# A change to a kernel

A Trainium2 kernel in raw Bass for eight cores. Each change is traced through the code before it is run; then its result is given, and at the end why.

## The inputs

From the reference program:

~~~python
D_MODEL = 1024
BATCH = 8
SEQ = 2048
DEPTH = 1
DEC_BATCH = 128
DEC_SEQ = 8
PAST_LEN = 16384
MIX_WIDTH = D_MODEL
A_HEADS = 4
A_HEAD_DIM = MIX_WIDTH // 2 // A_HEADS
A_WIDTH = A_HEADS * A_HEAD_DIM
B_HEADS = 4
B_HEAD_DIM = MIX_WIDTH // 2 // B_HEADS
B_WIDTH = B_HEADS * B_HEAD_DIM
IN_COLS = 4 * A_WIDTH + 4 * B_WIDTH
D_FF = ((-(-8 * D_MODEL // 3)) + 255) // 256 * 256
PLE_DIM = 256
CHUNK = 32
ROPE_BASE = 10000.0
NORM_EPS = 1e-5
DN_ALPHA = (2.0 * DEPTH) ** 0.25
DN_BETA = (8.0 * DEPTH) ** -0.25
def setup_inputs(seed: int = 0) -> dict:
    key = jax.random.key(seed)
    ks = jax.random.split(key, 24)
    nrm = lambda k, shape, scale: jax.random.normal(k, shape, jnp.float32) * scale
    return {
        "x_prompt": nrm(ks[0], (BATCH, SEQ, D_MODEL), 1.0),
        "x_sample": nrm(ks[1], (DEC_BATCH, DEC_SEQ, D_MODEL), 1.0),
        "p_prompt": nrm(ks[2], (DEPTH, BATCH, SEQ, PLE_DIM), 1.0),
        "p_sample": nrm(ks[3], (DEPTH, DEC_BATCH, DEC_SEQ, PLE_DIM), 1.0),
        "state_hgrn": nrm(ks[4], (DEPTH, DEC_BATCH, A_HEADS, A_HEAD_DIM, A_HEAD_DIM), 0.5),
        "state_ret": nrm(ks[5], (DEPTH, DEC_BATCH, B_HEADS, B_HEAD_DIM, B_HEAD_DIM), 0.5),
        "lb_logits": nrm(ks[6], (DEPTH + 1, A_WIDTH), 0.1),
        "w_in": nrm(ks[7], (DEPTH, D_MODEL, IN_COLS), D_MODEL ** -0.5),
        "a_norm_g": 1.0 + nrm(ks[8], (DEPTH, A_WIDTH), 0.01),
        "b_norm_g": 1.0 + nrm(ks[9], (DEPTH, B_WIDTH), 0.01),
        "b_norm_b": nrm(ks[10], (DEPTH, B_WIDTH), 0.01),
        "w_out": nrm(ks[11], (DEPTH, MIX_WIDTH, D_MODEL), DN_BETA * MIX_WIDTH ** -0.5),
        "ln1_g": 1.0 + nrm(ks[12], (DEPTH, D_MODEL), 0.01),
        "ln1_b": nrm(ks[13], (DEPTH, D_MODEL), 0.01),
        "w_ffn_gate": nrm(ks[14], (DEPTH, D_MODEL, D_FF), D_MODEL ** -0.5),
        "w_ffn_up": nrm(ks[15], (DEPTH, D_MODEL, D_FF), D_MODEL ** -0.5),
        "w_ffn_down": nrm(ks[16], (DEPTH, D_FF, D_MODEL), DN_BETA * D_FF ** -0.5),
        "ln2_g": 1.0 + nrm(ks[17], (DEPTH, D_MODEL), 0.01),
        "ln2_b": nrm(ks[18], (DEPTH, D_MODEL), 0.01),
        "w_ple_proj": nrm(ks[19], (DEPTH, PLE_DIM, D_MODEL), PLE_DIM ** -0.5),
        "w_ple_gate": nrm(ks[20], (DEPTH, D_MODEL, D_MODEL), D_MODEL ** -0.5),
        "b_ple_gate": nrm(ks[21], (DEPTH, D_MODEL), 0.01),
    }
~~~

## The kernel

This version passes the check below. Parts that the changes do not touch are left out, as marked.

~~~python
import collections
import contextlib
import math
import numpy as np
import concourse.bass as bass
import concourse.mybir as mybir
from concourse.bass_utils import run_bass_kernel_spmd
F32 = mybir.dt.float32
BF16 = mybir.dt.bfloat16
AF = mybir.ActivationFunctionType
ALU = mybir.AluOpType
NCORES = 8
D = 1024
DFF = 2816
NT = 17
NTOK = NT * 128
# ... lines 17 to 59 left out
SEMS = (
    "d_tab d_stg0 d_stg1 d_stg2 d_si0 d_si1 d_so0 d_so1 d_cs d_css d_kt0 d_kt1 d_kts d_nsp "
    "init0 init lbd oml consts cast_pool "
    "pe_pr ea ed pe_kv kvd pe_sc scd pe_o nrm pe_ms rln rs pe_ctr ob sq mix sbfA sbfB sta stb "
    "ln scan ex en qd kd sw rt rot lns scans exs els qs ks0 ktes kds s0b vm nrms "
# ... lines 65 to 71 stand in the diff
BTILES = [[0, 1, 2, 3], [4, 5, 6, 7], [8, 9, 10, 11], [12, 13, 14], [15, 16]]
NB = len(BTILES)
BTOK = [(b[0] * 128, len(b) * 128) for b in BTILES]
def n_chunks(G):
    return CHUNKS[G]
def weight_loads():
# ... lines 78 to 84 stand in the diff
    out += [(("wo", k), "pool") for k in range(8)]
    for G in range(NG):
        for part in ("wg", "wu"):
            out += [((part, G, kk), "pool") for kk in range(0, 8, 2)]
# ... lines 89 to 96 left out
SLOT, USES, BEFORE = [], [], []
for _n in range(len(LOADS)):
    _sl = _n % 2 if _n < MIXER_LOADS else (_n - MIXER_LOADS) % 3
    BEFORE.append(max([_k for _k in range(_n) if SLOT[_k] == _sl], default=None))
# ... lines 101 to 107 left out
def build():
    nc = bass.Bass("TRN2", target_bir_lowering=False, dynamic_dma_scratch_size=512)
    def din(name, shape, dt=F32):
        return nc.dram_tensor(name, list(shape), dt, kind="ExternalInput").ap()
    def dout(name, shape):
        return nc.dram_tensor(name, list(shape), F32, kind="ExternalOutput").ap()
# ... lines 114 to 130 left out
    def src_of(name):
        if name[0] == "x":
            return xT_d[name[1], name[2]], (2, 512)
        if name[0] == "w":
            _, p, grp, kk = name
# ... lines 136 to 153 left out
    with top:
        s = {n: top.enter_context(nc.semaphore(n)) for n in SEMS}
        def sbt(stack, name, shape, dt=F32):
            return stack.enter_context(nc.sbuf_tensor(name, list(shape), dt))
        ps = [top.enter_context(nc.psum_tensor("psb%d" % i, [128, 512], F32)) for i in range(8)]
        hT = sbt(top, "hT", [128, 8, NTOK], BF16)
# ... lines 160 to 164 left out
        def stage_in(e, name):
# ... lines 166 to 169 left out
            src = src_of(name)[0]
            dst = stage_view(name) if name[0] in ("wg", "wu", "wd") else stage[SLOT[n]][:, 0:math.prod(src.shape[1:])]
            e.dma_start(out=dst, in_=src).then_inc(s["d_stg%d" % SLOT[n]], 16)
        def stage_out(e, name, dst, factor=None):
            n = LOAD_NO[name]
            e.wait_ge(s["d_stg%d" % SLOT[n]], 16 * USES[n])
            if CAST_COUNT[name][0] == "act":
                e.activation(out=dst, in_=stage_view(name), func=AF.Copy).then_inc(s["cast_act"], 1)
            elif factor is not None:
                e.tensor_scalar(out=dst, in0=stage_view(name), scalar1=float(factor), scalar2=None, op0=ALU.mult).then_inc(
                    s["cast_" + CAST_COUNT[name][0]], 1)
            else:
                e.tensor_copy(out=dst, in_=stage_view(name)).then_inc(s["cast_" + CAST_COUNT[name][0]], 1)
# ... lines 183 to 185 left out
        phase_mixer(nc, s, ps, locals_of(
            hT=hT, stage=stage, sbt=sbt, tab_d=tab_d, sa_d=sa_d, sb_d=sb_d, nsa_s=nsa_s, nsb_s=nsb_s, nsa_p=nsa_p, nsb_p=nsb_p,
            cs_d=cs_d, css_d=css_d, stage_in=stage_in, stage_out=stage_out, wait_cast=wait_cast))
        phase_ffn(nc, s, ps, locals_of(
            hT=hT, stage=stage, sbt=sbt, x_ap=x_ap, y_ap=y_ap, pT_d=pT_d, ln1g=ln1g,
            ln1b=ln1b, ln2g=ln2g, ln2b=ln2b, bpg=bpg, stage_in=stage_in, stage_out=stage_out, wait_cast=wait_cast))
    return nc
# ... lines 193 to 229 stand in the diff
    return {w: n for n, w in enumerate(names)}
KVN = number(("kv", "skv"))
SCN = number(("sc", "ssc", "inter"))
ON = number(("o", "sintra", "smu"))
MSN = number(("ms", "sms"))
PN, EV = {}, {}
_na, _nd = 0, 0
for _j in range(8):
    for _u in range(16):
        _g = GROUPS[pass_of(_j)][_u // 4]
        _todo = [(_j, _g, _u % 4)] + ([(_j, _g, "s")] if _j in SAMPLE_IT and _u % 4 == 3 else [])
        for _p in _todo:
            PN[_p] = len(PN)
            if _g in "vk" or (_g == "q" and _j >= 4):
                _nd += 1
                EV[_p] = ("ed", _nd)
# ... lines 246 to 250 left out
def phase_mixer(nc, s, ps, g):
    hT, stage = g.hT, g.stage
    a1 = contextlib.ExitStack()
    with a1:
# ... lines 255 to 258 left out
        TH = g.sbt(a1, "TH", [128, 4, 512]); SQ = g.sbt(a1, "SQ", [128, 4, 512])
        LF = g.sbt(a1, "LF", [128, 2, 512]); EB = g.sbt(a1, "EB", [128, 2, 512])
        SG = g.sbt(a1, "SG", [128, 4, 512])
        qT = g.sbt(a1, "qT", [128, 4, 512], BF16); kT = g.sbt(a1, "kT", [128, 4, 512], BF16)
        ktok = g.sbt(a1, "ktok", [128, 4, 4, 128], BF16)
        V = [g.sbt(a1, "v%d" % i, [128, 4, 512], BF16) for i in range(2)]
# ... lines 265 to 267 left out
        ob = [g.sbt(a1, "ob%d" % i, [128, 512]) for i in range(2)]
        rs = [g.sbt(a1, "rs%d" % i, [128, 512]) for i in range(2)]
# ... lines 270 to 272 left out
        elast = g.sbt(a1, "elast", [128, 2, 4, 4]); elS = g.sbt(a1, "elS", [128, 4, 16])
        ca = g.sbt(a1, "ca", [128, 20])
# ... lines 275 to 280 stand in the diff
            return tab[:, o:o + w]
        def hs(h):
            return slice(h * 128, (h + 1) * 128)
        def h4(ap):
            return ap.rearrange("p (h t) -> p h t", h=4)
# ... lines 286 to 288 left out
        S0 = {"A": [wq[:, i * 2048:(i + 1) * 2048].bitcast(F32) for i in range(2)],
              "B": [thf[:, i * 1024:(i + 1) * 1024] for i in range(2)]}
# ... lines 291 to 299 left out
        csS = oS[:, 0:256].rearrange("p (a t) -> p a t", a=2)
# ... lines 301 to 303 left out
            return S0b[p].rearrange("p (j h v) -> p j h v", j=2, h=4)
        def wgt(j, grp):
# ... lines 306 to 311 stand in the diff
            return float(GAM[h] ** n)
        def sp(e):
            e.dma_start(out=tab[:], in_=g.tab_d).then_inc(s["d_tab"], 16)
            def s0_load(p, i):
                if i >= 2:
                    e.wait_ge(s["d_so%d" % (i % 2)], 16 * ((4 if p == "B" else 0) + i // 2))
                src = g.sa_d if p == "A" else g.sb_d
                e.dma_start(out=S0[p][i % 2], in_=src[i]).then_inc(s["d_si%d" % (i % 2)], 16)
            def s0_store(p, i):
                e.wait_ge(s["kvd"], KVN["skv", p, i, 1] + 1)
                dst = g.nsa_s if p == "A" else g.nsb_s
                e.dma_start(out=dst[i], in_=S0[p][i % 2]).then_inc(s["d_so%d" % (i % 2)], 16)
# ... lines 324 to 362 left out
        def pe(e):
            def product(p):
                j, grp, idx = p
                n = PN[p]
                bank = ps[n % 3]
# ... lines 368 to 377 left out
                t0 = (j % 4) * 512
                if grp == "v":
                    t0 = 2048 if idx == "s" else t0 + idx * 128
# ... lines 381 to 390 left out
            def kv(w):
# ... lines 392 to 394 left out
                sem, cnt = EV[j, "v", c]
# ... lines 396 to 401 left out
            def sc(w):
# ... lines 403 to 409 left out
                for c in range(4):
                    r = e.matmul(ps[3][:, hs(c)], lhsT=kT[:, h, hs(c)], rhs=qT[:, h, hs(c)], start=True, stop=True)
                r.then_inc(s["pe_sc"], 1)
            def out(w):
                _, j, h = w
                if ON[w] >= 2:
                    e.wait_ge(s["nrm"], ON[w] - 1)
                e.wait_ge(s["scd"], SCN["sc", j, h] + 1)
                e.wait_ge(s["sbf" + pass_of(j)], 4 * (j % 4) + 3)
                bank = o_bank(w)
                for c in range(4):
                    one = b_first(j, c)
                    r = e.matmul(bank[:, hs(c)], lhsT=V[j % 2][:, c, hs(h)], rhs=scm[:, h, hs(c)], start=(c == 0),
                                 stop=one, skip_group_check=True)
                    if not one:
                        r = e.matmul(bank[:, hs(c)], lhsT=Sbf[:, (4 * j + c) % 5, hs(h)], rhs=qT[:, h, hs(c)], start=False, stop=True,
                                     skip_group_check=True)
                r.then_inc(s["pe_o"], 1)
            def center(w):
# ... lines 429 to 435 stand in the diff
                p = w[1] if w[0] == "sms" else pass_of(w[1])
# ... lines 437 to 443 stand in the diff
                        for h in range(4):
                            r = e.matmul(ps[7][:, hs(h)].rearrange("p (j t) -> p j t", t=8), lhsT=onesb[:],
                                         rhs=epsb[:, 512 + 8 * h:520 + 8 * h][:, None, :].to_broadcast([128, 16, 8]),
                                         start=False, stop=True, skip_group_check=True)
                    else:
                        r = e.matmul(h4(ps[7][:]), lhsT=onesb[:], rhs=epsb[:, hs(w[2])][:, None, :].to_broadcast([128, 4, 128]),
                                     start=False, stop=True, skip_group_check=True)
                r.then_inc(s["pe_ms"], 1)
            def sample_scores(w):
                p = w[1]
                if p == "A":
# ... lines 455 to 458 left out
                for h in range(4):
                    r = e.matmul(ps[3][:, hs(h)], lhsT=kdS[p][:, h, :], rhs=qS[:, h, :], start=True, stop=True)
                r.then_inc(s["pe_sc"], 1)
            def sample_intra(w):
                p = w[1]
                if ON[w] >= 2:
                    e.wait_ge(s["nrm"], ON[w] - 1)
                e.wait_ge(s["scd"], SCN["ssc", p] + 1)
                bank = o_bank(w)
                for h in range(4):
                    r = e.matmul(bank[:, hs(h)], lhsT=vS[:, hs(h)], rhs=scmS[p][:, h, :], start=True, stop=True)
                r.then_inc(s["pe_o"], 1)
            def sample_inter(w):
                _, p, i = w
                e.wait_ge(s["s0b"], 8 * (p == "B") + i + 1)
                e.wait_ge(s["scd"], SCN[w])
                for h in range(4):
                    for jj in range(2):
                        o = h * 16 + jj * 8
                        r = e.matmul(ps[3][:, o:o + 8], lhsT=s0bv(p)[:, jj, h, :], rhs=qS[:, h, 16 * i + 8 * jj:16 * i + 8 * jj + 8],
                                     start=True, stop=True)
                r.then_inc(s["pe_sc"], 1)
            def sample_kv(w):
                _, p, i, q = w
                if i == 0:
                    e.wait_ge(s["d_kts"], 16 * (1 + (p == "B")))
                e.wait_ge(s["vm"], 16 * (p == "B") + 2 * i + 2)
# ... lines 486 to 491 left out
            def sample_mu(w):
                e.wait_ge(s["scd"], SCN["inter", "B", 7] + 1)
                e.wait_ge(s["nrm"], ON[w] - 1)
                e.matmul(o_bank(w)[:], lhsT=tc("ones"), rhs=oS[:], start=True, stop=True).then_inc(s["pe_o"], 1)
            e.wait_ge(s["d_tab"], 16)
            e.wait_ge(s["init"], 3)
            for it in range(9):
                for u in range(16):
                    if it < 8:
                        grp = GROUPS[pass_of(it)][u // 4]
# ... lines 502 to 525 left out
        def act(e):
            def prod_wait(p):
                e.wait_ge(s["pe_pr"], PN[p] + 1)
            def tanh_f(j, idx):
                prod_wait((j, "f", idx))
                if idx == "s":
                    dst = ob[0][:]
                else:
                    dst = TH[:, idx, :]
                    if j:
                        e.wait_ge(s["kd"], 4 * (j - 1) + idx + 1)
                e.activation(out=dst, in_=ps[PN[j, "f", idx] % 3][:], func=AF.Tanh, scale=0.5).then_inc(s["ea"], 1)
            def silu_q(j, idx):
                prod_wait((j, "q", idx))
                if idx == "s":
                    dst = ob[1][:]
                else:
                    dst = SQ[:, idx, :]
                    if j:
                        e.wait_ge(s["qd"], 4 * (j - 1) + idx + 1)
                e.activation(out=dst, in_=ps[PN[j, "q", idx] % 3][:], func=AF.Silu).then_inc(s["ea"], 1)
            def silu_g(j, idx):
                prod_wait((j, "g", idx))
                if idx == "s":
                    if j == 4:
# ... lines 551 to 559 stand in the diff
                e.wait_ge(s["ea"], EV[j, "f", h][1])
                if n >= 2:
                    e.wait_ge(s["kd"], n - 1)
                e.activation(out=LF[:, n % 2, :], in_=TH[:, h, :], func=AF.Ln, scale=aH[:, h:h + 1], bias=aB[:, h:h + 1]).then_inc(s["ln"], 1)
            def exps(j, h):
                n = 4 * j + h
                e.wait_ge(s["scan"], n + 1)
                if n >= 2:
                    e.wait_ge(s["qd"], n - 1)
                e.activation(out=EB[:, n % 2, :], in_=LF[:, n % 2, :], func=AF.Exp).then_inc(s["ex"], 1)
                e.wait_ge(s["ex"], n + 1)
                e.activation(out=LF[:, n % 2, :], in_=LF[:, n % 2, :], func=AF.Exp, scale=-1.0).then_inc(s["en"], 1)
            def ln_s():
                e.wait_ge(s["ea"], EV[0, "f", "s"][1])
                for h in range(4):
                    r = e.activation(out=rs[1][:, hs(h)], in_=ob[0][:, hs(h)], func=AF.Ln, scale=aH[:, h:h + 1], bias=aB[:, h:h + 1])
                r.then_inc(s["lns"], 1)
            def exps_s():
                e.wait_ge(s["scans"], 1)
                e.activation(out=oS[:], in_=rs[1][:], func=AF.Exp).then_inc(s["exs"], 1)
                e.wait_ge(s["exs"], 1)
                e.activation(out=rs[1][:], in_=rs[1][:], func=AF.Exp, scale=-1.0).then_inc(s["exs"], 1)
            def swap(j, grp, idx):
# ... lines 583 to 589 left out
                bank = ps[PN[p] % 3]
                e.activation(out=sw[n % 2][0:64, :], in_=bank[64:128, :], func=AF.Copy)
                e.activation(out=sw[n % 2][64:128, :], in_=bank[0:64, :], func=AF.Copy).then_inc(s["sw"], 1)
            def turn_keys(j, pr):
                if j < 4:
                    e.wait_ge(s["kd"], 4 * j + 2 * pr + 2)
                else:
                    e.wait_ge(s["rot"], ROT[j, "k", 2 * pr + 1] + 1)
                if j:
                    e.wait_ge(s["pe_kv"], KVN["kv", j - 1, 3] + 1)
                e.dma_start_transpose(out=ktok[:, 2 * pr:2 * pr + 2].rearrange("p h c k -> p (h c) k"),
                                      in_=kT[:, 2 * pr:2 * pr + 2, :].rearrange("p h t -> p (h t)")).then_inc(s["d_kt%d" % pr], 16)
            def turn_sample(p):
                e.wait_ge(s["ktes"], 1 + (p == "B"))
                if p == "B":
                    e.wait_ge(s["pe_kv"], KVN["skv", "A", 7, 1] + 1)
                e.dma_start_transpose(out=kS[:], in_=kteS[p].rearrange("p h t -> p (h t)")).then_inc(s["d_kts"], 16)
            def state_copy(j, c):
# ... lines 608 to 610 left out
                e.wait_ge(s["kvd"], KVN["kv", j, c] + 1)
                e.wait_ge(s["pe_o"], ON["o", j - 1, 3] + 1)
                for h in range(4):
# ... lines 614 to 622 stand in the diff
                    else:
                        e.wait_ge(s["nrm"], ON["smu", "B"] + 1)
                    src = oS[:]
                else:
                    _, j, h = w
                    if pass_of(j) == "A":
                        e.wait_ge(s["pe_o"], ON["o", j, h] + 1)
# ... lines 630 to 680 stand in the diff
                        if u in (5, 6):
                            out_copy(j, u - 5)
                        if u in (6, 7):
                            square(("ms", j, u - 6))
                        if u in (8, 9):
                            if it == 7 and u == 8:
                                root(("sms", "B"))
                            root(("ms", j, u - 8))
                        if u in (10, 11):
                            out_copy(j, u - 8)
                        if u in (11, 12):
                            square(("ms", j, u - 9))
# ... lines 693 to 722 stand in the diff
                            swap(4, "kq"[u // 4 - 1], "s")
                        if u in (8, 10):
# ... lines 725 to 734 stand in the diff
                e.wait_ge(s["pe_pr"], PN[p] + 1)
            def v_evict(j, idx):
                prod_wait((j, "v", idx))
                bank = ps[PN[j, "v", idx] % 3]
                if idx == "s":
                    if j == 4:
                        e.wait_ge(s["vm"], 16)
                        e.wait_ge(s["pe_o"], ON["sintra", "A"] + 1)
                    dst = vS[:]
                else:
                    if j >= 2:
                        e.wait_ge(s["pe_o"], ON["o", j - 2, 3] + 1)
                    dst = V[j % 2][:, idx, :]
                if j < 4:
                    e.tensor_copy(out=dst, in_=bank[:]).then_inc(s["ed"], 1)
                else:
                    vs = tc("vss" if idx == "s" else "vs")
                    e.tensor_tensor(out=h4(dst), in0=h4(bank[:]), in1=vs[:, :, None].to_broadcast([128, 4, 128]),
                                    op=ALU.mult).then_inc(s["ed"], 1)
            def chain(w):
# ... lines 755 to 764 left out
                for h in range(4):
                    if b_first(j, c):
                        r = e.tensor_copy(out=Z[:, h, :], in_=ps[6][:, hs(h)])
                    else:
                        sc = elast[:, jp % 2, h, cp:cp + 1] if j < 4 else gdec(h, 128)
# ... lines 770 to 803 left out
                e.tensor_copy(out=oS[:], in_=o_bank(w)[:]).then_inc(s["nrm"], 1)
            def sample_add(w):
# ... lines 806 to 808 left out
                dst = h4(oS[:])[:, :, 16 * i:16 * i + 16]
# ... lines 810 to 828 left out
                e.tensor_tensor(out=oS[:], in0=oS[:], in1=o_bank(w)[:], op=ALU.subtract).then_inc(s["nrm"], 1)
# ... lines 830 to 834 left out
            def qk(j, h):
                n = 4 * j + h
                e.wait_ge(s["ex"], n + 1)
                e.wait_ge(s["ea"], EV[j, "q", h][1])
                if j:
                    e.wait_ge(s["pe_o"], ON["o", j - 1, h] + 1)
                e.tensor_copy(out=elast[:, j % 2, h, :], in_=EB[:, n % 2, 127:512:128])
                e.scalar_tensor_tensor(out=qT[:, h, :], in0=SQ[:, h, :], scalar=aN[:, h:h + 1], in1=EB[:, n % 2, :],
                                       op0=ALU.mult, op1=ALU.mult).then_inc(s["qd"], 1)
                e.wait_ge(s["en"], n + 1)
                if j:
                    e.wait_ge(s["d_kt%d" % (h // 2)], 16 * j)
                e.scalar_tensor_tensor(out=kT[:, h, :], in0=TH[:, h, :], scalar=1.0, in1=LF[:, n % 2, :],
                                       op0=ALU.subtract, op1=ALU.mult).then_inc(s["kd"], 1)
            def scan_s():
                e.wait_ge(s["lns"], 1)
                e.tensor_tensor_scan(out=rs[1][:], data0=rs[0][:], data1=rs[1][:], initial=0.0, op0=ALU.mult, op1=ALU.add).then_inc(s["scans"], 1)
            def qk_s():
                e.wait_ge(s["exs"], 1)
                e.wait_ge(s["ea"], EV[0, "q", "s"][1])
                e.tensor_copy(out=elS[:].rearrange("p h j -> p (h j)"), in_=oS[:, 7:512:8]).then_inc(s["els"], 1)
                e.tensor_tensor(out=qS[:].rearrange("p h t -> p (h t)"), in0=ob[1][:], in1=oS[:], op=ALU.mult).then_inc(s["qs"], 1)
                e.wait_ge(s["exs"], 2)
                e.scalar_tensor_tensor(out=ob[0][:], in0=ob[0][:], scalar=1.0, in1=rs[1][:], op0=ALU.subtract, op1=ALU.mult).then_inc(s["ks0"], 1)
                e.wait_ge(s["ks0"], 1)
                for h in range(4):
                    r = e.tensor_scalar(out=rs[1][:, hs(h)], in0=ob[0][:, hs(h)], scalar1=aN[:, h:h + 1], scalar2=None, op0=ALU.mult)
                r.then_inc(s["ks0"], 1)
                e.wait_ge(s["ks0"], 2)
                e.wait_ge(s["els"], 1)
                e.tensor_tensor(out=kteS["A"].rearrange("p h (j t) -> p (h j) t", t=8), in0=rs[1][:].rearrange("p (n t) -> p n t", t=8),
                                in1=elS[:].rearrange("p h j -> p (h j)")[:, :, None].to_broadcast([128, 64, 8]), op=ALU.mult).then_inc(s["ktes"], 1)
                e.tensor_copy(out=kdS["A"].rearrange("p h t -> p (h t)"), in_=rs[1][:]).then_inc(s["kds"], 1)
            def rotate(j, grp, idx):
# ... lines 869 to 871 left out
                bank = ps[PN[p] % 3]
# ... lines 873 to 883 left out
                e.tensor_tensor(out=view(T0), in0=view(bank[:]), in1=cos, op=ALU.mult).then_inc(s["ed"], 1)
                e.tensor_tensor(out=view(sw[n % 2]), in0=view(sw[n % 2]), in1=sin, op=ALU.mult).then_inc(s["rt"], 1)
                if idx == "s":
                    dst = (qS if grp == "q" else kdS["B"]).rearrange("p h t -> p (h t)")
                    if grp == "q":
                        e.wait_ge(s["pe_sc"], SCN["inter", "A", 7] + 1)
                else:
                    dst = (qT if grp == "q" else kT)[:, idx, :]
                    if grp == "q":
                        e.wait_ge(s["pe_o"], ON["o", j - 1, idx] + 1)
                    else:
                        e.wait_ge(s["pe_sc"], SCN["sc", j - 1, idx] + 1)
                        e.wait_ge(s["d_kt%d" % (idx // 2)], 16 * j)
                e.wait_ge(s["ed"], EV[p][1]); e.wait_ge(s["rt"], n + 1)
                e.tensor_tensor(out=dst, in0=T0, in1=sw[n % 2], op=ALU.add).then_inc(s["rot"], 1)
                if idx == "s" and grp == "k":
                    e.wait_ge(s["rot"], n + 1)
# ... lines 901 to 938 stand in the diff
            e.tensor_tensor(out=oml, in0=tc("l0"), in1=tc("l1"), op=ALU.subtract).then_inc(s["lbd"], 1)
            e.wait_ge(s["oml"], 1)
            e.tensor_scalar(out=aH, in0=oml, scalar1=0.5, scalar2=None, op0=ALU.mult).then_inc(s["consts"], 1)
            e.tensor_scalar(out=aB, in0=oml, scalar1=-0.5, scalar2=1.0, op0=ALU.mult, op1=ALU.add).then_inc(s["consts"], 1)
            e.tensor_scalar(out=aN, in0=oml, scalar1=-0.5, scalar2=None, op0=ALU.mult).then_inc(s["consts"], 1)
            e.wait_ge(s["consts"], 3)
            e.wait_ge(s["init"], 3)
# ... lines 946 to 954 stand in the diff
                        if it == 4 and u == 3:
                            v_evict(4, "s")
                    for w in slot_work(it, u):
                        if w[0] == "kv":
                            chain(w)
                        elif w[0] == "sc":
                            mask(w)
                        elif w[0] == "ssc":
                            sample_mask(w)
                        elif w[0] == "sintra":
                            sample_first(w)
                        elif w[0] == "inter":
                            sample_add(w)
                        elif w[0] == "skv":
# ... lines 969 to 1006 stand in the diff
                        if it == 4 and u in (8, 12):
                            rotate(4, "kq"[u // 4 - 2], "s")
        def pool(e):
            e.memset(smask[:], 1.0).then_inc(s["init0"], 1)
            e.memset(rs[0][:], 1.0).then_inc(s["init0"], 1)
            e.memset(epsc, EPS).then_inc(s["init0"], 1)
            e.wait_ge(s["init0"], 3)
            e.memset(smask[:, 0:512:128], 0.0).then_inc(s["init"], 1)
            e.memset(rs[0][:, 0:512:8], 0.0).then_inc(s["init"], 1)
            e.memset(onesb[:], 1.0).then_inc(s["init"], 1)
            def dst_of(name):
# ... lines 1018 to 1023 left out
                _, p, grp, kk = name
                return (wA if p == "A" else wB)[:, GROUPS[p].index(grp), 2 * kk:2 * kk + 2, :]
            def sample_in(p, i):
                n = 8 * (p == "B") + i
                e.wait_ge(s["d_si%d" % (i % 2)], 16 * (4 * (p == "B") + i // 2 + 1))
                if i:
                    e.wait_ge(s["pe_sc"], SCN["inter", p, i - 1] + 1)
                e.tensor_copy(out=S0b[p], in_=S0[p][i % 2]).then_inc(s["s0b"], 1)
                sem, cnt = EV[0 if p == "A" else 4, "v", "s"]
                e.wait_ge(s[sem], cnt)
                if i:
                    e.wait_ge(s["pe_kv"], KVN["skv", p, i - 1, 1] + 1)
# ... lines 1036 to 1059 left out
def phase_ffn(nc, s, ps, g):
    hT = g.hT
    st_ = contextlib.ExitStack()
    with st_:
# ... lines 1064 to 1086 left out
        def hs(h):
            return slice(h * 128, (h + 1) * 128)
# ... lines 1089 to 1159 left out
        def pe(e):
# ... lines 1161 to 1170 left out
            def gate_up(G, b, c):
                m = CH[G, b, c]
                t0, n = BTOK[b]
# ... lines 1174 to 1184 left out
                bank = u_bank(G, m)
# ... lines 1186 to 1258 left out
        def act(e):
# ... lines 1260 to 1265 left out
            def turn(n):
# ... lines 1267 to 1269 left out
                dst = hT[:, :, hs(n)] if n < NT else h2T[:]
# ... lines 1271 to 1311 left out
        def dve(e):
# ... lines 1313 to 1332 left out
            def norm(n):
                p, t = n % 2, n % NT
                if n == 0:
                    e.wait_ge(s["gsc"], 1); e.wait_ge(s["bsc"], 1)
                if n == NT:
                    e.wait_ge(s["d_gbc"], 32); e.wait_ge(s["d_bbc"], 32)
                e.scalar_tensor_tensor(out=R[:, t, :], in0=R[:, t, :], scalar=mv2[p][:, 0:1], in1=g_bc[:],
                                       op0=ALU.subtract, op1=ALU.mult).then_inc(s["lnc"], 1)
                e.wait_ge(s["rs2"], n + 1); e.wait_ge(s["lnc"], n + 1)
                e.scalar_tensor_tensor(out=R[:, t, :], in0=R[:, t, :], scalar=rs2[p][:, 0:1], in1=b_bc[:],
                                       op0=ALU.mult, op1=ALU.add).then_inc(s["lnr"], 1)
# ... lines 1344 to 1413 left out
        def pool(e):
            def root(n):
                e.wait_ge(s["t2"], n + 1)
                if n >= 2:
                    e.wait_ge(s["lnr"], n - 1)
                e.tensor_tensor(out=rs2[n % 2][:], in0=t2a[n % 2][:], in1=cm05[:, 0:1], op=ALU.pow).then_inc(s["rs2"], 1)
# ... lines 1420 to 1460 left out
_CACHE = {}
def make_in_maps(inputs):
# ... lines 1463 to 1469 stand in the diff
        x, xs = f(inputs["x_prompt"][c]), f(inputs["x_sample"][16 * c:16 * c + 16].reshape(128, D))
        states = lambda a: f(a[0, 16 * c:16 * c + 16].reshape(8, 2, 4, 128, 128).transpose(0, 3, 1, 2, 4).reshape(8, 128, 1024))
# ... lines 1472 to 1486 left out
def kernel(**inputs):
# ... lines 1488 to 1492 left out
    rs = res.results
# ... lines 1494 to 1501 left out
~~~

## The check

Each version is built for the chip and then run in the instruction-level simulator with its race detector on. The run must end, and the outputs must be finite and agree with the reference within bounds. A version can fail by a data race, a semaphore race, a deadlock, NaN or inf, wrong values, a read of memory that it has not written, or a refusal by the build. The simulator fills memory that was never written with NaN and refuses most reads of bytes that still belong to an earlier tile. The race detector takes semaphore waits and drains, with what follows from them, as order. Queue order serves between TensorE's matmuls and transposes, except in the row-tile case below; on another engine it does not order a compute instruction's write after an earlier compute instruction's read, whatever the distance. It also counts as data races, when nothing orders them, two engines on one PSUM bank and 32-partition quadrant, reads included; two matmuls from different row tiles of one tiling mode into one bank and quadrant; and two Pool instructions in which different Q7 cores both read or both write the same 16 partitions, the cores being counted from each operand's start partition. A wait on an engine's compute instruction covers its earlier compute instructions. Most reads of SBUF or PSUM bytes last written under another tensor's name are refused, padding included.

## Change 1, to the kernel above

~~~diff
--- before.py
+++ after.py
@@ -65,7 +65,7 @@
     "d_x0 d_x1 d_gbc d_bbc d_bpg d_p0 d_y0 d_t0 d_t1 "
     "pe_wo r1 st mv t2 rs2 lnc lnr hb pe_g pe_u sg act pe_dn radd gsc bsc "
     "pTb pe_gt pe_pp gadd gsig gmul y cm").split()
-GROUPS = {"A": "fqvg", "B": "vkqg"}
+GROUPS = {"A": "fqgv", "B": "vkqg"}
 NG = 6
 CHUNKS = (4, 4, 2, 4, 4, 4)
 COL0 = [128 * sum(CHUNKS[:G]) for G in range(NG)]
@@ -78,7 +78,7 @@
     out = [(("x", 0, kk), "pool") for kk in range(4)]
     out += [(("w", "A", "f", kk), "pool") for kk in range(4)]
     out.append((("xs",), "pool"))
-    out += [(("w", "A", grp, kk), "pool") for grp in "qvg" for kk in range(4)]
+    out += [(("w", "A", grp, kk), "pool") for grp in "qgv" for kk in range(4)]
     out.append((("eps",), "pool"))
     out += [(("x", b, kk), "pool") for b in (1, 2, 3) for kk in range(4)]
     out += [(("w", "B", grp, kk), "pool") for grp in "vkqg" for kk in range(4)]
@@ -193,37 +193,46 @@
 def locals_of(**kw):
     return collections.namedtuple("Phase", list(kw))(**kw)
 SAMPLE_IT = {0: "A", 4: "B"}
+SAMPLE_AT = {"A": ((1, 8), (1, 10), (2, 0), (2, 6), (2, 8), (2, 10), (3, 0), (3, 7)),
+             "B": tuple((it, u) for it in (5, 6) for u in (5, 8, 11, 14))}
 def pass_of(j):
     return "A" if j < 4 else "B"
 def slot_work(it, u):
     out = []
     j = it - 1
     if j >= 0:
-        if u < 4:
-            out += [("kv", j, u), ("sc", j, u)]
-        if it in (1, 5) and u == 3:
+        if (it, u) in ((1, 6), (5, 3)):
             out.append(("ssc", pass_of(it)))
-        if it in (1, 5) and u == 4:
+        if (it, u) in ((1, 7), (5, 4)):
             out.append(("sintra", pass_of(it)))
-        if it == 7 and u == 4:
-            out.append(("smu", "B"))
-        if it in (3, 7) and u == 6:
-            out.append(("sms", pass_of(it)))
         if pass_of(j) == "A":
-            at = {5: ("o", j, 0), 6: ("o", j, 1), 7: ("ms", j, 0), 8: ("ms", j, 1), 10: ("o", j, 2), 11: ("o", j, 3),
-                  12: ("ms", j, 2), 13: ("ms", j, 3)}
-            out += [at[u]] if u in at else []
+            if 4 <= u < 8:
+                out.append(("kv", j, u - 4))
+            if 2 <= u < 6:
+                out.append(("sc", j, u - 2))
+            if 8 <= u < 12:
+                out.append(("o", j, u - 8))
+            if (it, u) == (3, 11):
+                out.append(("sms", "A"))
+            first = 12 if it < 4 else 11
+            if first <= u < first + 4:
+                out.append(("ms", j, u - first))
         else:
+            if u < 4:
+                out += [("kv", j, u), ("sc", j, u)]
+            if it == 7 and u == 4:
+                out.append(("smu", "B"))
+            if it == 7 and u == 6:
+                out.append(("sms", "B"))
             at = {5: [("o", j, 0)], 6: [("o", j, 1), ("ctr", j, 0)], 7: [("ctr", j, 1), ("ms", j, 0)], 8: [("ms", j, 1)],
                   10: [("o", j, 2)], 11: [("o", j, 3), ("ctr", j, 2)], 12: [("ctr", j, 3), ("ms", j, 2)], 13: [("ms", j, 3)]}
             out += at[u] if u in at else []
-        if it in (1, 2, 5, 6):
-            for q in range(4):
-                i = 4 * (it in (2, 6)) + q
-                if u == (5, 8, 11, 14)[q]:
-                    out += [("inter", pass_of(it), i), ("skv", pass_of(it), i, 0)]
-                if u == (5, 8, 11, 14)[q] + 1:
-                    out.append(("skv", pass_of(it), i, 1))
+        p = pass_of(it)
+        for i, at in enumerate(SAMPLE_AT[p]):
+            if (it, u) == at:
+                out += [("inter", p, i), ("skv", p, i, 0)]
+            if (it, u) == (at[0], at[1] + 1):
+                out.append(("skv", p, i, 1))
     return out
 def number(kinds):
     names = [w for it in range(9) for u in range(16) for w in slot_work(it, u) if w[0] in kinds]
@@ -275,6 +284,10 @@
         qS = g.sbt(a1, "qS", [128, 4, 128], BF16); kS = g.sbt(a1, "kS", [128, 4, 128], BF16)
         vS = g.sbt(a1, "vS", [128, 512], BF16)
         gS = g.sbt(a1, "gS", [128, 512]); oS = g.sbt(a1, "oS", [128, 512])
+        hB = hT[:].rearrange("p a b -> p (a b)")[:, 4 * NTOK:8 * NTOK]
+        SGS = [SG, hB[:, 0:4096].bitcast(F32).rearrange("p (h t) -> p h t", h=4)]
+        ob += [hB[:, 4096 + i * 1024:5120 + i * 1024].bitcast(F32) for i in range(2)]
+        rs += [hB[:, 6144 + i * 1024:7168 + i * 1024].bitcast(F32) for i in range(2)]
         oml, aH, aB, aN, epsc = ca[:, 0:4], ca[:, 4:8], ca[:, 8:12], ca[:, 12:16], ca[:, 16:17]
         def tc(name):
             o, w = TAB[name]
@@ -306,6 +319,14 @@
             return (wA if j < 4 else wB)[:, GROUPS[pass_of(j)].index(grp)]
         def o_bank(w):
             return ps[4 + ON[w] % 2]
+        def ob_of(w):
+            return ob[MSN[w] % depth(w)]
+        def rs_of(w):
+            return rs[MSN[w] % depth(w)]
+        def depth(w):
+            return 4 if (w[1] if w[0] == "sms" else pass_of(w[1])) == "A" else 2
+        def sg_of(j):
+            return SGS[j % 2] if j < 4 else SG
         def b_first(j, c):
             return c == 0 and j in (0, 4)
         def gdec(h, n):
@@ -429,7 +450,7 @@
                 _, j, h = w
                 e.wait_ge(s["ob"], 4 * (j - 4) + h + 1)
                 bank = o_bank(("o", j, h))
-                e.matmul(bank[:], lhsT=tc("ones"), rhs=ob[MSN["ms", j, h] % 2][:], start=False, stop=True,
+                e.matmul(bank[:], lhsT=tc("ones"), rhs=ob_of(("ms", j, h))[:], start=False, stop=True,
                          skip_group_check=True).then_inc(s["pe_ctr"], 1)
             def means(w):
                 n = MSN[w]
@@ -437,7 +458,7 @@
                 e.wait_ge(s["sq"], n + 1)
                 if n:
                     e.wait_ge(s["rln"], n)
-                r = e.matmul(ps[7][:], lhsT=tc("ones"), rhs=ob[n % 2][:], start=True, stop=(p == "A"),
+                r = e.matmul(ps[7][:], lhsT=tc("ones"), rhs=ob_of(w)[:], start=True, stop=(p == "A"),
                              skip_group_check=(p == "B"))
                 if p == "B":
                     if w[0] == "sms":
@@ -551,9 +572,10 @@
                         e.wait_ge(s["mix"], MSN["sms", "A"] + 1)
                     dst = gS[:]
                 else:
-                    if j:
-                        e.wait_ge(s["mix"], MSN["ms", j - 1, idx] + 1)
-                    dst = SG[:, idx, :]
+                    back = 2 if j <= 4 else 1
+                    if j >= back:
+                        e.wait_ge(s["mix"], MSN["ms", j - back, idx] + 1)
+                    dst = sg_of(j)[:, idx, :]
                 e.activation(out=dst, in_=ps[PN[j, "g", idx] % 3][:], func=AF.Silu).then_inc(s["ea"], 1)
             def ln_f(j, h):
                 n = 4 * j + h
@@ -614,9 +636,9 @@
                     r = e.activation(out=Sbf[:, n % 5, hs(h)], in_=Z[:, h, :], func=AF.Copy, scale=gdec(h, 128))
                 r.then_inc(s["sbfB"], 1)
             def square(w):
-                n = MSN[w]
-                if n >= 2:
-                    e.wait_ge(s["pe_ms"], n - 1)
+                n, d = MSN[w], depth(w)
+                if n >= d:
+                    e.wait_ge(s["pe_ms"], n - d + 1)
                 if w[0] == "sms":
                     if w[1] == "A":
                         e.wait_ge(s["scd"], SCN["inter", "A", 7] + 1)
@@ -630,51 +652,51 @@
                     else:
                         e.wait_ge(s["pe_ctr"], 4 * (j - 4) + h + 1)
                     src = o_bank(("o", j, h))[:]
-                e.activation(out=ob[n % 2][:], in_=src, func=AF.Square).then_inc(s["sq"], 1)
+                e.activation(out=ob_of(w)[:], in_=src, func=AF.Square).then_inc(s["sq"], 1)
             def out_copy(j, h):
                 n = MSN["ms", j, h]
                 e.wait_ge(s["pe_o"], ON["o", j, h] + 1)
                 if n >= 2:
                     e.wait_ge(s["pe_ms"], n - 1)
-                e.activation(out=ob[n % 2][:], in_=o_bank(("o", j, h))[:], func=AF.Copy, scale=-1.0).then_inc(s["ob"], 1)
+                e.activation(out=ob_of(("ms", j, h))[:], in_=o_bank(("o", j, h))[:], func=AF.Copy, scale=-1.0).then_inc(s["ob"], 1)
             def root(w):
                 n = MSN[w]
                 p = w[1] if w[0] == "sms" else pass_of(w[1])
                 e.wait_ge(s["pe_ms"], n + 1)
-                if n >= 2:
-                    e.wait_ge(s["mix"], n - 1)
-                e.activation(out=rs[n % 2][:], in_=ps[7][:], func=AF.Ln, bias=epsc if p == "A" else 0.0).then_inc(s["rln"], 1)
+                if n >= depth(w):
+                    e.wait_ge(s["mix"], n - depth(w) + 1)
+                r = rs_of(w)
+                e.activation(out=r[:], in_=ps[7][:], func=AF.Ln, bias=epsc if p == "A" else 0.0).then_inc(s["rln"], 1)
                 e.wait_ge(s["rln"], n + 1)
-                e.activation(out=rs[n % 2][:], in_=rs[n % 2][:], func=AF.Exp, scale=-0.5).then_inc(s["rs"], 1)
+                e.activation(out=r[:], in_=r[:], func=AF.Exp, scale=-0.5).then_inc(s["rs"], 1)
             e.wait_ge(s["lbd"], 1)
             e.activation(out=oml, in_=oml, func=AF.Sigmoid, scale=-1.0).then_inc(s["oml"], 1)
             e.wait_ge(s["consts"], 3)
             for it in range(9):
                 j = it - 1
                 for u in range(16):
+                    if 1 <= it < 5 and u == 0:
+                        exps(j, 3)
+                        if j:
+                            root(("ms", j - 1, 3))
+                        if it == 1:
+                            ln_s()
+                    if 1 <= it < 5 and u == 1:
+                        turn_keys(j, 1)
+                        if it == 1:
+                            exps_s()
+                            turn_sample("A")
                     if it < 4:
-                        if u < 4:
-                            tanh_f(it, u)
-                        if 4 <= u < 8:
-                            silu_q(it, u - 4)
-                        if it == 0 and u == 3:
-                            tanh_f(0, "s")
-                        if it == 0 and u == 7:
-                            silu_q(0, "s")
-                    if it in (3, 7) and u == 5:
-                        square(("sms", pass_of(it)))
-                    if 0 <= j < 4:
-                        if u in (6, 7):
-                            square(("ms", j, u - 6))
-                        if u == 8:
-                            if it == 3:
-                                root(("sms", "A"))
-                            root(("ms", j, 0))
-                            root(("ms", j, 1))
-                        if u in (11, 12):
-                            square(("ms", j, u - 9))
-                        if u in (13, 14):
-                            root(("ms", j, u - 11))
+                        if u < 12:
+                            (tanh_f, silu_q, silu_g)[u // 4](it, u % 4)
+                        if it == 0 and u in (3, 7, 11):
+                            (tanh_f, silu_q, silu_g)[u // 4](0, "s")
+                    if (it, u) == (3, 10):
+                        square(("sms", "A"))
+                    if (it, u) == (7, 5):
+                        square(("sms", "B"))
+                    if 0 <= j < 4 and 8 <= u < 12:
+                        square(("ms", j, u - 8))
                     if j >= 4:
                         if u < 4:
                             state_copy(j, u)
@@ -693,30 +715,28 @@
                         if u in (13, 14):
                             root(("ms", j, u - 11))
                     if it < 4:
-                        if u == 8:
+                        if u == 12:
                             ln_f(it, 0)
                             ln_f(it, 1)
-                        if u == 9:
+                            if it == 3:
+                                root(("sms", "A"))
+                        if u == 13:
                             exps(it, 0)
                             ln_f(it, 2)
-                        if u == 10:
+                        if u == 14:
                             exps(it, 1)
                             ln_f(it, 3)
-                        if u == 11:
+                        if u == 15:
                             exps(it, 2)
-                        if u == 12:
-                            exps(it, 3)
-                            if it == 0:
-                                ln_s()
-                        if u == 13:
                             turn_keys(it, 0)
-                            if it == 0:
-                                exps_s()
-                        if u == 15:
-                            turn_keys(it, 1)
-                            if it == 0:
-                                turn_sample("A")
-                    elif it < 8:
+                    if it < 4 and j >= 0 and u in (13, 14, 15):
+                        root(("ms", j, u - 13))
+                    if it == 4 and u in (12, 13):
+                        root(("ms", j, u - 12))
+                    if it == 4 and u == 14:
+                        root(("ms", 3, 2))
+                        root(("ms", 3, 3))
+                    if 4 <= it < 8:
                         if 4 <= u < 12:
                             swap(it, "kq"[u // 4 - 1], u % 4)
                         if it == 4 and u in (7, 11):
@@ -725,10 +745,10 @@
                             turn_keys(it, u // 2 - 4)
                         if it == 4 and u == 12:
                             turn_sample("B")
-                if it < 8:
+                if 4 <= it < 8:
                     for idx in range(4):
                         silu_g(it, idx)
-                    if it in SAMPLE_IT:
+                    if it == 4:
                         silu_g(it, "s")
         def dve(e):
             def prod_wait(p):
@@ -901,38 +921,44 @@
                     for h in range(4):
                         r = e.tensor_scalar(out=kteS["B"][:, h, :], in0=kdS["B"][:, h, :], scalar1=gdec(h, 8), scalar2=None, op0=ALU.mult)
                     r.then_inc(s["ktes"], 1)
+            def gate(j, h):
+                e.wait_ge(s["sq"], MSN["ms", j, h] + 1)
+                e.wait_ge(s["ea"], EV[j, "g", h][1])
+                e.scalar_tensor_tensor(out=sg_of(j)[:, h, :], in0=o_bank(("o", j, h))[:], scalar=tc("ag")[:, h:h + 1], in1=sg_of(j)[:, h, :],
+                                       op0=ALU.mult, op1=ALU.mult).then_inc(s["nrm"], 1)
             def norm(w):
                 n = MSN[w]
                 _, j, h = w
-                bank = o_bank(("o", j, h))
-                gn = tc("ag" if j < 4 else "bg")
+                r = rs_of(w)
+                t0 = (j % 4) * 512
                 e.wait_ge(s["rs"], n + 1)
-                e.scalar_tensor_tensor(out=rs[n % 2][:], in0=bank[:], scalar=gn[:, h:h + 1], in1=rs[n % 2][:],
-                                       op0=ALU.mult, op1=ALU.mult).then_inc(s["nrm"], 1)
-                e.wait_ge(s["nrm"], ON["o", j, h] + 1)
-                e.wait_ge(s["ea"], EV[j, "g", h][1])
-                t0 = (j % 4) * 512
                 if j < 4:
-                    e.tensor_tensor(out=hT[:, h, t0:t0 + 512], in0=rs[n % 2][:], in1=SG[:, h, :], op=ALU.mult).then_inc(s["mix"], 1)
-                else:
-                    e.scalar_tensor_tensor(out=hT[:, 4 + h, t0:t0 + 512], in0=rs[n % 2][:], scalar=tc("bb")[:, h:h + 1], in1=SG[:, h, :],
+                    e.wait_ge(s["nrm"], ON["o", j, h] + 1)
+                    e.tensor_tensor(out=hT[:, h, t0:t0 + 512], in0=sg_of(j)[:, h, :], in1=r[:], op=ALU.mult).then_inc(s["mix"], 1)
+                else:
+                    e.scalar_tensor_tensor(out=r[:], in0=o_bank(("o", j, h))[:], scalar=tc("bg")[:, h:h + 1], in1=r[:],
+                                           op0=ALU.mult, op1=ALU.mult).then_inc(s["nrm"], 1)
+                    e.wait_ge(s["nrm"], ON["o", j, h] + 1)
+                    e.wait_ge(s["ea"], EV[j, "g", h][1])
+                    e.scalar_tensor_tensor(out=hT[:, 4 + h, t0:t0 + 512], in0=r[:], scalar=tc("bb")[:, h:h + 1], in1=SG[:, h, :],
                                            op0=ALU.add, op1=ALU.mult).then_inc(s["mix"], 1)
             def norm_s(p):
                 n = MSN["sms", p]
+                r_s = rs_of(("sms", p))
                 gn = tc("ag" if p == "A" else "bg")
                 e.wait_ge(s["rs"], n + 1)
                 for h in range(4):
-                    r = e.scalar_tensor_tensor(out=rs[n % 2][:, hs(h)], in0=oS[:, hs(h)], scalar=gn[:, h:h + 1], in1=rs[n % 2][:, hs(h)],
+                    r = e.scalar_tensor_tensor(out=r_s[:, hs(h)], in0=oS[:, hs(h)], scalar=gn[:, h:h + 1], in1=r_s[:, hs(h)],
                                                op0=ALU.mult, op1=ALU.mult)
                 r.then_inc(s["nrms"], 1)
                 e.wait_ge(s["nrms"], 1 + (p == "B"))
                 if p == "A":
                     e.wait_ge(s["ea"], EV[0, "g", "s"][1])
-                    e.tensor_tensor(out=hT[:, 0:4, 2048:2176], in0=h4(rs[n % 2][:]), in1=h4(gS[:]), op=ALU.mult).then_inc(s["mix"], 1)
+                    e.tensor_tensor(out=hT[:, 0:4, 2048:2176], in0=h4(r_s[:]), in1=h4(gS[:]), op=ALU.mult).then_inc(s["mix"], 1)
                 else:
                     e.wait_ge(s["ea"], EV[4, "g", "s"][1])
                     for h in range(4):
-                        r = e.scalar_tensor_tensor(out=hT[:, 4 + h, 2048:2176], in0=rs[n % 2][:, hs(h)], scalar=tc("bb")[:, h:h + 1],
+                        r = e.scalar_tensor_tensor(out=hT[:, 4 + h, 2048:2176], in0=r_s[:, hs(h)], scalar=tc("bb")[:, h:h + 1],
                                                    in1=gS[:, hs(h)], op0=ALU.add, op1=ALU.mult)
                     r.then_inc(s["mix"], 1)
             e.wait_ge(s["d_tab"], 16)
@@ -946,9 +972,19 @@
             for it in range(9):
                 j = it - 1
                 for u in range(16):
-                    if it < 4 and 8 <= u < 12:
-                        v_evict(it, u - 8)
-                        if it == 0 and u == 11:
+                    if 1 <= it < 5 and u == 0:
+                        qk(j, 3)
+                        if j:
+                            norm(("ms", j - 1, 2))
+                    if 1 <= it < 5 and u == 1:
+                        if j:
+                            norm(("ms", j - 1, 3))
+                        if it == 1:
+                            scan_s()
+                            qk_s()
+                    if it < 4 and 12 <= u:
+                        v_evict(it, u - 12)
+                        if it == 0 and u == 15:
                             v_evict(0, "s")
                     if 4 <= it < 8 and u < 4:
                         v_evict(it, u)
@@ -969,38 +1005,32 @@
                             sample_state(w)
                         elif w[0] == "smu":
                             sample_center(w)
-                    if it in (3, 7) and u == 8:
+                    if 0 <= j < 4 and 9 <= u < 13:
+                        gate(j, u - 9)
+                    if (it, u) in ((3, 13), (7, 8)):
                         norm_s(pass_of(it))
-                    if 0 <= j < 4:
-                        if u in (8, 9):
-                            norm(("ms", j, u - 8))
-                        if u == 13:
-                            norm(("ms", j, 2))
-                        if u == 15:
-                            norm(("ms", j, 3))
+                    if 0 <= j < 4 and u in (14, 15):
+                        norm(("ms", j, u - 14))
+                    if it == 4 and u == 15:
+                        norm(("ms", 3, 2))
+                        norm(("ms", 3, 3))
                     if j >= 4:
                         if u in (9, 10):
                             norm(("ms", j, u - 9))
                         if u in (14, 15):
                             norm(("ms", j, u - 12))
                     if it < 4:
-                        if u == 9:
+                        if u == 12:
                             scan(it, 0)
                             scan(it, 1)
-                        if u == 10:
+                        if u == 13:
                             qk(it, 0)
                             scan(it, 2)
-                        if u == 11:
+                        if u == 14:
                             qk(it, 1)
                             scan(it, 3)
-                        if u == 12:
+                        if u == 15:
                             qk(it, 2)
-                        if u == 13:
-                            qk(it, 3)
-                            if it == 0:
-                                scan_s()
-                        if u == 14 and it == 0:
-                            qk_s()
                     elif it < 8:
                         if 5 <= u < 13:
                             rotate(it, "kq"[(u - 1) // 4 - 1], (u - 1) % 4)
@@ -1463,7 +1493,7 @@
     tab, eps, cs, css = host_tables(inputs)
     f = lambda a: np.ascontiguousarray(np.asarray(a, dtype=np.float32))
     w_in = f(inputs["w_in"][0])
-    cols = [1, 0, 2, 3, 6, 5, 4, 7]
+    cols = [1, 0, 3, 2, 6, 5, 4, 7]
     wl = np.stack([w_in[:, 512 * c:512 * c + 512].reshape(4, 2, 128, 512).transpose(0, 2, 1, 3).reshape(4, 128, 1024) for c in cols], 0)
     maps = []
     for c in range(NCORES):
~~~

### Trace

1. Hunks in order.
 - `GROUPS["A"]` and the load order go from f,q,v,g to f,q,g,v.
 - `SAMPLE_AT` and `slot_work`: in pass A, sc moves to u 2-5, kv to 4-7, o to 8-11 and ms to 12-15 (11-14 when it=4). The sample steps get listed slots.
 - `hB`, the upper half of `hT`, backs `SGS[1]`, `ob[2..3]` and `rs[2..3]`. `depth` is 4 in A and 2 in B.
 - `center` and `means` use `ob_of`.
 - `silu_g` waits two iterations back.
 - `square`, `out_copy` and `root` use the depths.
 - The ACT and DVE schedules move. exps/qk of head 3 and the sample chain go into the next iteration.
 - A new `gate` reads the o bank and writes SG in place. `norm` in A multiplies SG by rs.
 - Host `cols` becomes [1,0,3,2,...].

2. Weights. The old cols 1,0,2,3 stood for f,q,v,g, so f,q,g,v is 1,0,3,2, as written. `dst_of` uses `GROUPS[p].index(grp)`, and so does `wgt`. These agree.

3. Space in `hB`. It has 4·2176 = 8704 bf16 columns. SGS[1] takes 0:4096, ob 4096:6144, rs 6144:8192, which fits. Pass A writes `hT[:, h, ...]` with h<4 and `hT[:, 0:4, 2048:2176]`, disjoint from hB. All names are views of hT, and rows 4-7 are fully rewritten in pass B. Whether an unseen view also sits in hT's upper half cannot be read from the printed lines.

4. Counter `ea`. EV for it=0 runs f0-3, fs, q0-3, qs, g0-3, gs. ACT emits `(tanh_f, silu_q, silu_g)[u // 4]` with the sample after u=3,7,11, the same order. v counts on `ed` in order at u=12-15. In pass B, silu_g still comes at the end of the iteration.

5. MSN. ms(0,·)=0-3, ms(1,·)=4-7, sms A=8, ms(2,·)=9-12, ms(3,·)=13-16, ms(4,0)=17. ACT roots at it=3: (1,3) at u=0, sms at u=12, then (2,0),(2,1),(2,2), then (2,3) at it=4 u=0. At it=4, (3,0) and (3,1) follow at u=12 and 13, and (3,2),(3,3) at u=14. DVE norms keep the same order, with norm_s at u=13 before norm(2,0) at u=14. So `rln`, `rs` and `mix` match MSN.

6. Does `sq` match too? At it=3 ACT squares (2,0) at u=8, (2,1) at u=9, then sms at u=10 before (2,2). The counts become 9, 10, 11, 12, 13. But means(sms), n=8, waits only for sq ≥ 9, which square(2,0) meets. It reads ob[0], which square(sms) writes as the 11th. By that wait alone this is a race.

7. Tested against PE's earlier waits. At (3,11) `slot_work` lists o(2,3) before sms. ON: sintra A=0, o(0,·)=1-4, o(1,·)=5-8, o(2,·)=9-12. o(2,3) waits `nrm` ≥ 11, which includes gate(2,1). That gate waits `sq` ≥ MSN+1 = 11, the sms square itself. So PE cannot reach means(sms) before ob[0] is written, assuming PE walks the list in order as DVE visibly does; the PE loop is left out. gate(2,0) waits 10 and gate(2,2) waits 12, each at or beyond its own square.

8. Could that skew deadlock? gate(2,1) needs square(sms), which needs sample_add(A,7), placed at (3,7) on PE and DVE. square(2,1) precedes it and needs o(2,1), which waits nrm ≥ 9, gate(1,3). o(2,2) needs gate(2,0), which needs square(2,1). No cycle forms.

9. PSUM banks 4/5. ACT's square and DVE's gate read one bank, but gate waits for the square. The next o into that bank waits `nrm` ≥ ON−1, that bank's gate. Bank 7: means n waits rln ≥ n, after the previous root's Ln read.

10. Rings in pass A. square n waits pe_ms ≥ n−3, so the user of the slot four back is finished. root n waits mix ≥ n−3 likewise. Crossing to B: n=17 takes rs[1]/ob[1], last used by 13, and waits for 16; n=18 takes rs[0]/ob[0], last used by 16, and waits for 17. Both are covered.

11. Does pass B overwrite hB too early? norm(4,0) writes hB 0:512, SGS[1] head 0, last read by norm 13. Its rs came from a root that waited mix ≥ 16. norm(4,1) writes hB 2176:2688, head 2, read by norm 15; its root waited mix ≥ 17, all of A. The DVE write after a DVE read is therefore ordered by DVE→ACT→DVE semaphores. Rows 6-7 over ob/rs come later still, with pe_ms waits inside the roots.

12. SG reuse. silu_g(2) into SGS[0] waits mix of ms(0,idx). silu_g(4) has back=2, so it waits for j=2, the last user of SG. From j=5, back=1. gate waits `ea` before its in-place write, and norm waits nrm ≥ ON+1 before reading.

13. Sample buffers. ob[0], ob[1], rs[1] and the mask rs[0] live until qk_s at it=1 u=1. ACT's `turn_sample("A")` waits `ktes` before square(0,0). The later `kds` read of rs[1] precedes gate(0,0) on DVE. PE's o(0,2) waits for that gate, and root(0,1) waits for a later means. Ordered.

14. Head 3 moved. At it=1 u=0 ACT issues exps(0,3) with scan(0,3) from DVE u=14; qk(0,3) waits ex. tanh_f(1,3) at u=3 waits kd ≥ 4, available. At u=13, ln_f(it,2) waits qk(it,0), whose exps precede it. qT, kT and elast writes wait pe_o of the previous j, and o waited `sbfA`. turn_keys(j,1) at u=1 waits kd 4j+4 and precedes kv at u=4.

15. it=4. g products at u=12-15 have three banks and no ACT eviction until the end. g3 at u=15 needs silu_g(4,0), behind root(3,3) at u=14, which needs means(3,3). With `first` = 11 that means is at u=14, before g3, so the cycle is avoided. rotate(4,q,3) at u=12 needs o(3,3) at u=11. Its write-after-read on A's buffers follows turn_keys(3,1), which waited kd 16 ahead of the swaps.

16. Samples on Pool. sample_in i waits inter i−1 and skv i−1. New slots (2,0),(2,6),(2,8),(2,10),(3,0),(3,7) keep increasing order, and PE and DVE take the same list. Pool's interleaving with casts and the release of `wq` are in left-out lines and remain a residual risk.

17. Weighing. No printed line gives a fault. The riskiest new access is means(sms) reading ob[0] under a too-small sq wait; it is closed by gate's `e.wait_ge(s["sq"], MSN["ms", j, h] + 1)` through o(2,3)'s nrm wait. The forecast is that the version passes, with doubt left for the unseen Pool and PE loops.

Verdict before the run: it passes the check (chance of passing: 77 in 100).

### Result

The version passed the check. It also gave the right result on a Trainium2 chip.

## Why change 1 passed

A near version failed with a data race:

~~~text
PsumBankConflict: PSUM bank conflict (core 0): DVE READ(psb5) and the earlier Activation READ(psb5) both use PSUM bank 5, partitions 0-31, and nothing orders them: the earlier instruction is Activation instruction #47 and engine DVE is only synchronized with Activation instructions through #43.
Prior Instruction I-2797 : ACT Activation out=[dt.float32@ob0_set:[[512, 128], [1, 512]]] in=[dt.float32@psb5_set:[[512, 128], [1, 512]], 0, 1, 0] func=ActivationFunctionType.Square  update:S[sq]++1
[cut]
~~~

From that version to this one (the hunks that bear on the fault; 5 others are left out):

~~~diff
--- before.py
+++ after.py
@@ -436,7 +436,4 @@
                 if ON[w] >= 2:
                     e.wait_ge(s["nrm"], ON[w] - 1)
-                    last = OORDER[ON[w] - 2]
-                    if last[0] == "o":
-                        e.wait_ge(s["sq"], MSN["ms", last[1], last[2]] + 1)
                 e.wait_ge(s["scd"], SCN["sc", j, h] + 1)
                 e.wait_ge(s["sbf" + pass_of(j)], 4 * (j % 4) + 3)
@@ -925,5 +923,5 @@
                     r.then_inc(s["ktes"], 1)
             def gate(j, h):
-                e.wait_ge(s["pe_o"], ON["o", j, h] + 1)
+                e.wait_ge(s["sq"], MSN["ms", j, h] + 1)
                 e.wait_ge(s["ea"], EV[j, "g", h][1])
                 e.scalar_tensor_tensor(out=sg_of(j)[:, h, :], in0=o_bank(("o", j, h))[:], scalar=tc("ag")[:, h:h + 1], in1=sg_of(j)[:, h, :],
@@ -998,6 +996,4 @@
                         elif w[0] == "sc":
                             mask(w)
-                        elif w[0] == "o" and j < 4:
-                            gate(j, w[2])
                         elif w[0] == "ssc":
                             sample_mask(w)
@@ -1010,4 +1006,6 @@
                         elif w[0] == "smu":
                             sample_center(w)
+                    if 0 <= j < 4 and 9 <= u < 13:
+                        gate(j, u - 9)
                     if (it, u) in ((3, 13), (7, 8)):
                         norm_s(pass_of(it))
~~~

`gate` is the easiest place to break. It is a new DVE read of the o bank, while ACT's `square` reads the same bank. The PSUM skill page decides the case: ScalarE and VectorE may not use one bank and quadrant at once, reads included; unordered pairs collided on trn2.

This version's `e.wait_ge(s["sq"], MSN["ms", j, h] + 1)` orders them. For j = 2, where the sample square comes third, the waits of 10, 11 and 12 for heads 0 to 2 are at or beyond the 9th, 10th and 12th increments that are their own squares.

The near version's gate waited for `pe_o`, which frees both readers together, and for an `ea` count that ACT reaches an iteration before the square. Its `sq` wait stood in PE's `out`, where it protected the next matmul but not DVE. The message shows this: an ACT Square from psb5 into ob0, instruction #47, with DVE synchronized only through #43. In pass A, the only pass with a `gate`, just (0,0) and (1,0) pair ob0 with psb5; the earlier, (0,0), is the likely pair.

With `sq` inside `gate`, the PE waits become redundant, because `nrm` now implies the square. Before the change, `norm` read the bank after `rs`, which followed square, means and root.

The trace in hindsight. The forecast was right. Step 9 decided it: "gate waits for the square". One small false step: step 13, "the mask rs[0] live until qk_s"; its last printed reader is `scan_s` (`data0=rs[0][:]`), just before `qk_s`, and the conclusion stands. The recounts in steps 5 to 8 and 10 to 12 hold: sms 8, `nrm` ≥ 11 reaching gate(2,1), and `sq` 11 being the sample square. Steps 3, 7 and 16 leaned on left-out lines: other views in hT, PE's loop, and Pool's interleaving. The simulator pass settles these doubts for the checked run, and the separate chip run gave the right result.

To carry over. When a change lets a second engine read a PSUM bank directly, check that it waits for the other engine's read of that bank, and not only for the matmul that both wait on.
